# Forming the low-order weight halves of the first expert block on GpSimd instead of VectorE

A Trainium2 kernel in raw Bass, reviewed for correctness before it was run.

## The reference

~~~python
import math
import jax, jax.numpy as jnp
from jax import lax
import numpy as np
D_MODEL = 1024
BATCH = 1
SEQ = 1024
DEPTH = 1
DEC_BATCH = 8
DEC_SEQ = 16
PAST_LEN = 1024
CHUNK = 64
GMLP_CHUNK = 128
GMLP_WIDTH = D_MODEL // 2
GMLP_HEADS = 4
GMLP_HEAD_DIM = GMLP_WIDTH // GMLP_HEADS
SSM_WIDTH = D_MODEL - GMLP_WIDTH
SSM_GROUP = 16
SSM_GROUPS = SSM_WIDTH // SSM_GROUP
SSM_STATE = 64
MIX_WIDTH = GMLP_WIDTH + SSM_WIDTH
IN_WIDTH = 2 * GMLP_WIDTH + SSM_WIDTH
N_EXPERTS = 16
N_EXPERT_GROUPS = 4
EXPERTS_PER_GROUP = N_EXPERTS // N_EXPERT_GROUPS
TOP_K = 2
D_EXPERT = D_MODEL // 2
EPS = 1e-6
DT_MIN = 1e-3
DT_MAX = 1e-1
kernel_name = 'hybrid_gmlp_s5_moe_stream_step'
F32 = jnp.float32
def rmsnorm(x, g):
    xf = x.astype(F32)
    y = xf * lax.rsqrt(jnp.mean(xf * xf, axis=-1, keepdims=True) + EPS)
    return (y * g.astype(F32)).astype(x.dtype)
def gmlp_mix(uv, v_gain, w_s, b_s):
    z = jax.nn.gelu(uv.astype(F32))
    u, v = z[..., :GMLP_WIDTH], z[..., GMLP_WIDTH:]
    vc = v - jnp.mean(v, axis=-1, keepdims=True)
    vn = vc * lax.rsqrt(jnp.mean(vc * vc, axis=-1, keepdims=True) + EPS) * v_gain.astype(F32)
    bt, seq_len, _ = vn.shape
    pad = (-seq_len) % GMLP_CHUNK
    n_chunks = (seq_len + pad) // GMLP_CHUNK
    vp = jnp.pad(vn, ((0, 0), (0, pad), (0, 0)))
    vp = vp.reshape(bt, n_chunks, GMLP_CHUNK, GMLP_HEADS, GMLP_HEAD_DIM)
    pos = jnp.arange(GMLP_CHUNK)
    mask = (pos[None, :] // CHUNK) <= (pos[:, None] // CHUNK)
    w = jnp.where(mask[None], w_s.astype(F32), 0.0)
    mixed = jnp.einsum('hij,bcjhd->bcihd', w, vp) + b_s.astype(F32).T[None, None, :, :, None]
    mixed = mixed.reshape(bt, n_chunks * GMLP_CHUNK, GMLP_WIDTH)[:, :seq_len]
    return u * mixed, vn
def s5_combine(e1, e2):
    ar1, ai1, br1, bi1 = e1
    ar2, ai2, br2, bi2 = e2
    ar = ar1 * ar2 - ai1 * ai2
    ai = ar1 * ai2 + ai1 * ar2
    br = ar2 * br1 - ai2 * bi1 + br2
    bi = ar2 * bi1 + ai2 * br1 + bi2
    return (ar, ai, br, bi)
def s5_mix(u, h0_re, h0_im, a_re, a_im, log_dt, b_re, b_im, c_re, c_im, d_skip):
    a_re = a_re.astype(F32)
    a_im = a_im.astype(F32)
    dt = jnp.exp(log_dt.astype(F32))[:, None]
    mag = jnp.exp(a_re * dt)
    ang = a_im * dt
    lb_re = mag * jnp.cos(ang)
    lb_im = mag * jnp.sin(ang)
    num_re = lb_re - 1.0
    num_im = lb_im
    den = a_re * a_re + a_im * a_im
    coef_re = (num_re * a_re + num_im * a_im) / den
    coef_im = (num_im * a_re - num_re * a_im) / den
    b_re = b_re.astype(F32)
    b_im = b_im.astype(F32)
    bb_re = coef_re[..., None] * b_re - coef_im[..., None] * b_im
    bb_im = coef_re[..., None] * b_im + coef_im[..., None] * b_re
    bu_re = jnp.einsum('blgq,gpq->blgp', u, bb_re)
    bu_im = jnp.einsum('blgq,gpq->blgp', u, bb_im)
    elems = (jnp.broadcast_to(lb_re, bu_re.shape), jnp.broadcast_to(lb_im, bu_re.shape), bu_re, bu_im)
    p_re, p_im, h_re, h_im = lax.associative_scan(s5_combine, elems, axis=1)
    if h0_re is not None:
        s_re = h0_re.astype(F32)[:, None]
        s_im = h0_im.astype(F32)[:, None]
        h_re = h_re + p_re * s_re - p_im * s_im
        h_im = h_im + p_re * s_im + p_im * s_re
    y = (jnp.einsum('blgp,gqp->blgq', h_re, c_re.astype(F32))
         - jnp.einsum('blgp,gqp->blgq', h_im, c_im.astype(F32))
         + d_skip.astype(F32) * u)
    return y, h_re[:, -1], h_im[:, -1]
def moe(h, w_router, b_router, w_gate, w_up, w_down):
    logits = h.astype(F32) @ w_router.astype(F32) + b_router.astype(F32)
    scores = jax.nn.softmax(logits, axis=-1)
    n_tok = scores.shape[0]
    grouped = scores.reshape(n_tok, N_EXPERT_GROUPS, EXPERTS_PER_GROUP)
    group_score = jnp.sum(lax.top_k(grouped, TOP_K)[0], axis=-1)
    g_idx = jnp.argmax(group_score, axis=-1)
    in_group = (jnp.arange(N_EXPERTS) // EXPERTS_PER_GROUP)[None, :] == g_idx[:, None]
    vals, idx = lax.top_k(jnp.where(in_group, scores, -jnp.inf), TOP_K)
    weights = vals / jnp.sum(vals, axis=-1, keepdims=True)
    gate = jnp.sum(weights[..., None] * jax.nn.one_hot(idx, N_EXPERTS, dtype=F32), axis=1)
    y = jnp.zeros(h.shape, F32)
    for e in range(N_EXPERTS):
        he = jax.nn.silu(h @ w_gate[e]) * (h @ w_up[e])
        y = y + gate[:, e:e + 1] * (he @ w_down[e]).astype(F32)
    return y.astype(h.dtype)
def layer(x, c, h0_re, h0_im, w_ada, b_ada, g_mix, g_ffn, w_in, v_gain, w_s, b_s,
          a_re, a_im, log_dt, b_re, b_im, c_re, c_im, d_skip, w_glu, b_glu, w_out,
          w_router, b_router, w_gate, w_up, w_down):
    bt, seq_len, _ = x.shape
    mod = (jax.nn.silu(c) @ w_ada + b_ada)[:, None, :]
    shift_m, scale_m, gate_m, shift_f, scale_f, gate_f = jnp.split(mod, 6, axis=-1)
    h = rmsnorm(x, g_mix) * (1 + scale_m) + shift_m
    proj = h @ w_in
    a_out, v_rows = gmlp_mix(proj[..., :2 * GMLP_WIDTH], v_gain, w_s, b_s)
    ub = proj[..., 2 * GMLP_WIDTH:].reshape(bt, seq_len, SSM_GROUPS, SSM_GROUP).astype(F32)
    y_ssm, h_re, h_im = s5_mix(ub, h0_re, h0_im, a_re, a_im, log_dt, b_re, b_im, c_re, c_im, d_skip)
    y_ssm = jax.nn.gelu(y_ssm.reshape(bt, seq_len, SSM_WIDTH))
    b_out = y_ssm * jax.nn.sigmoid(y_ssm @ w_glu.astype(F32) + b_glu.astype(F32))
    mixed = jnp.concatenate([a_out, b_out], axis=-1).astype(x.dtype)
    x = x + gate_m * (mixed @ w_out)
    h2 = rmsnorm(x, g_ffn) * (1 + scale_f) + shift_f
    ffn = moe(h2.reshape(bt * seq_len, D_MODEL), w_router, b_router, w_gate, w_up, w_down)
    x = x + gate_f * ffn.reshape(bt, seq_len, D_MODEL)
    return x, h_re, h_im, v_rows.astype(x.dtype)
def setup_inputs(seed: int = 0) -> dict:
    key = jax.random.key(seed)
    ks = jax.random.split(key, 32)
    def nrm(k, shape, scale):
        return jax.random.normal(k, shape, F32) * scale
    n_idx = jnp.arange(SSM_STATE, dtype=F32)
    ssm_state_shape = (DEPTH, DEC_BATCH, SSM_GROUPS, SSM_STATE)
    return {
        'x_prompt': nrm(ks[0], (BATCH, SEQ, D_MODEL), 1.0),
        'x_sample': nrm(ks[1], (DEC_BATCH, DEC_SEQ, D_MODEL), 1.0),
        'c_prompt': nrm(ks[2], (BATCH, D_MODEL), 1.0),
        'c_sample': nrm(ks[3], (DEC_BATCH, D_MODEL), 1.0),
        'state_s5_re': nrm(ks[4], ssm_state_shape, 0.5),
        'state_s5_im': nrm(ks[5], ssm_state_shape, 0.5),
        'w_ada': nrm(ks[6], (DEPTH, D_MODEL, 6 * D_MODEL), 0.5 * D_MODEL ** -0.5),
        'b_ada': nrm(ks[7], (DEPTH, 6 * D_MODEL), 0.02),
        'g_norm_mix': 1.0 + nrm(ks[8], (DEPTH, D_MODEL), 0.02),
        'g_norm_ffn': 1.0 + nrm(ks[9], (DEPTH, D_MODEL), 0.02),
        'w_in': nrm(ks[10], (DEPTH, D_MODEL, IN_WIDTH), D_MODEL ** -0.5),
        'gmlp_v_gain': 1.0 + nrm(ks[11], (DEPTH, GMLP_WIDTH), 0.02),
        'gmlp_w_spatial': nrm(ks[12], (DEPTH, GMLP_HEADS, GMLP_CHUNK, GMLP_CHUNK), 0.5 * GMLP_CHUNK ** -0.5),
        'gmlp_b_spatial': 1.0 + nrm(ks[13], (DEPTH, GMLP_HEADS, GMLP_CHUNK), 0.1),
        's5_a_re': -0.5 + nrm(ks[14], (DEPTH, SSM_GROUPS, SSM_STATE), 0.01),
        's5_a_im': math.pi * n_idx + nrm(ks[15], (DEPTH, SSM_GROUPS, SSM_STATE), 0.01),
        's5_log_dt': jax.random.uniform(ks[16], (DEPTH, SSM_GROUPS), F32, math.log(DT_MIN), math.log(DT_MAX)),
        's5_b_re': nrm(ks[17], (DEPTH, SSM_GROUPS, SSM_STATE, SSM_GROUP), (2 * SSM_GROUP) ** -0.5),
        's5_b_im': nrm(ks[18], (DEPTH, SSM_GROUPS, SSM_STATE, SSM_GROUP), (2 * SSM_GROUP) ** -0.5),
        's5_c_re': nrm(ks[19], (DEPTH, SSM_GROUPS, SSM_GROUP, SSM_STATE), SSM_STATE ** -0.5),
        's5_c_im': nrm(ks[20], (DEPTH, SSM_GROUPS, SSM_GROUP, SSM_STATE), SSM_STATE ** -0.5),
        's5_d': nrm(ks[21], (DEPTH, SSM_GROUPS, SSM_GROUP), 1.0),
        's5_w_glu': nrm(ks[22], (DEPTH, SSM_WIDTH, SSM_WIDTH), SSM_WIDTH ** -0.5),
        's5_b_glu': nrm(ks[23], (DEPTH, SSM_WIDTH), 0.02),
        'w_out': nrm(ks[24], (DEPTH, MIX_WIDTH, D_MODEL), MIX_WIDTH ** -0.5),
        'w_router': nrm(ks[25], (D_MODEL, N_EXPERTS), D_MODEL ** -0.5),
        'b_router': nrm(ks[26], (N_EXPERTS,), 0.01),
        'w_gate': nrm(ks[27], (DEPTH, N_EXPERTS, D_MODEL, D_EXPERT), D_MODEL ** -0.5),
        'w_up': nrm(ks[28], (DEPTH, N_EXPERTS, D_MODEL, D_EXPERT), D_MODEL ** -0.5),
        'w_down': nrm(ks[29], (DEPTH, N_EXPERTS, D_EXPERT, D_MODEL), D_EXPERT ** -0.5),
        'g_final': 1.0 + nrm(ks[30], (D_MODEL,), 0.02),
    }
def reference(x_prompt, x_sample, c_prompt, c_sample, state_s5_re, state_s5_im,
              w_ada, b_ada, g_norm_mix, g_norm_ffn, w_in, gmlp_v_gain, gmlp_w_spatial, gmlp_b_spatial,
              s5_a_re, s5_a_im, s5_log_dt, s5_b_re, s5_b_im, s5_c_re, s5_c_im, s5_d, s5_w_glu, s5_b_glu,
              w_out, w_router, b_router, w_gate, w_up, w_down, g_final):
    xp = x_prompt
    xs = x_sample
    sp_re, sp_im, ss_re, ss_im, v_new = [], [], [], [], []
    for l in range(DEPTH):
        p = (w_ada[l], b_ada[l], g_norm_mix[l], g_norm_ffn[l], w_in[l], gmlp_v_gain[l],
             gmlp_w_spatial[l], gmlp_b_spatial[l], s5_a_re[l], s5_a_im[l], s5_log_dt[l],
             s5_b_re[l], s5_b_im[l], s5_c_re[l], s5_c_im[l], s5_d[l], s5_w_glu[l], s5_b_glu[l],
             w_out[l], w_router, b_router, w_gate[l], w_up[l], w_down[l])
        xp, hp_re, hp_im, _ = layer(xp, c_prompt, None, None, *p)
        xs, hs_re, hs_im, vs = layer(xs, c_sample, state_s5_re[l], state_s5_im[l], *p)
        sp_re.append(hp_re)
        sp_im.append(hp_im)
        ss_re.append(hs_re)
        ss_im.append(hs_im)
        v_new.append(vs)
    y_prompt = rmsnorm(xp, g_final)
    y_sample = rmsnorm(xs, g_final)
    return (y_prompt, y_sample, jnp.stack(sp_re), jnp.stack(sp_im), jnp.stack(ss_re), jnp.stack(ss_im), jnp.stack(v_new))
_drawn_inputs = setup_inputs
def setup_inputs(seed=0):
    import zlib
    import numpy as np
    out = dict(_drawn_inputs(seed))
    spreads = {}
    factors = {'g_norm_mix': 2.684,
     'gmlp_v_gain': 21.09,
     's5_a_re': 45.316,
     's5_b_glu': 21.823,
     'b_router': 4.608,
     'g_final': 21.096,
     'g_norm_ffn': 2.985}
    for name, (base, spread) in spreads.items():
        noise = np.random.default_rng([zlib.crc32(name.encode()), seed]).standard_normal(out[name].shape)
        drawn = base * np.exp(spread * noise) if base else spread * noise
        out[name] = __import__('jax').numpy.asarray(drawn.astype(out[name].dtype))
    for name, factor in factors.items():
        out[name] = (out[name] * factor).astype(out[name].dtype)
    return out
~~~

## The kernel before

This version passed the check below.

Parts that the change does not touch are left out, as marked.

~~~python
import math
from contextlib import ExitStack
import concourse.bass as bass
from concourse import mybir
ALU = mybir.AluOpType
ACT = mybir.ActivationFunctionType
AX = mybir.AxisListType
F32 = mybir.dt.float32
I32 = mybir.dt.int32
BF16 = mybir.dt.bfloat16
F32R = mybir.dt.float32r
P = 128
D = 1024
KD = D // P
SEQ, DB, DS = 1024, 8, 16
NT = (SEQ + DB * DS) // P
TP = SEQ // P
TOK = NT * P
NC = 1 + DB
CG = 32
GW = D // 2
GH = 4
KG = GW // P
SG, SQ, SS = 32, 16, 64
PR = SG // 2
L = 8
CH = TOK // L
CP = SEQ // L
SB = 2
NE, NG, EG = 16, 4, 4
DE = D // 2
KE = DE // P
TOP = 2 * P
BN = 192
REST = BN - P
STRIDE = 2 * P
MID = 160
WIDE, MIDDLE = 6, 12
XB = P
XROUNDS = (TOK - XB) // XB
EXTRA = 16
MAXB = NE + EXTRA
COLS = 2 * NE + EXTRA
LAST_AT = NE * STRIDE + EXTRA * XB
YROWS = LAST_AT + XB
AHEAD = 3
SLOTS, SLW = 2 * KE + KE, D
EPS = 1e-6
PI = math.pi
TWO_PI_HI = 6.28125
TWO_PI_MID = 0.0019340515136718750
TWO_PI_LO = 2 * math.pi - TWO_PI_HI - TWO_PI_MID
assert max((2 * TOK - k * (BN + 1)) // XB + k for k in range(2, 5)) == EXTRA and L * SQ == P and 2 * REST == P
def hybrid_step(nc, x_prompt, x_sample, c_prompt, c_sample, state_re, state_im, w_ada, b_ada, g_mix, g_ffn,
# ... lines 55 to 58 left out
    with ctx:
        def sb(name, shape, dt=F32):
            return ctx.enter_context(nc.sbuf_tensor(name, shape, dt))
        def sem(name):
            return ctx.enter_context(nc.semaphore(name))
        ctx.enter_context(nc.allow_non_contiguous_dma(reason="small parameter tables"))
        ub_d = nc.dram_tensor("ub_scratch", (GW, L, CH), F32).ap()
        y_d = nc.dram_tensor("y_scratch", (GW, L, CH), F32).ap()
        h2_d = nc.dram_tensor("h2_scratch", (TOK, D), F32).ap()
        list_d = nc.dram_tensor("list_scratch", (P, COLS), I32).ap()
        ys_d = nc.dram_tensor("expert_rows", (YROWS, D), F32).ap()
# ... lines 70 to 88 left out
        E = area("RW", 0, 2, PR, P)
        H = area("RD", 0, 2, 2, SB, CH)
# ... lines 91 to 97 left out
        U = area("RE", 0, SG, CH)
        yT = area("RA", 0, KG, L * CH)
        W = area("RF", 0, 2, PR, L + 1, SQ)
        X1 = area("RE", 0, NT, D)
        MT = area("RG", 0, SG, P)
# ... lines 103 to 129 left out
        KT = area("RE", 0, SG, P, parts=SQ)
# ... lines 131 to 141 left out
        XR = area("RB", 0, 2, D)
        OUT = area("RB", 2048, D)
        OUT_REST = area("RB", 3072, D)
# ... lines 145 to 168 left out
        WO_PIECES = [(0, 0), (0, 2), (0, 4), (0, 6), (1, 4), (1, 6), (1, 0), (1, 2)]
        SLICE_ORDER = [(kind, (pair, kh)) for pair in range(KE // 2) for kind in ("gate", "up") for kh in range(2)] \
            + [("down", f) for f in range(KE)]
        SMALL_ORDER = [(kind, q) for q in range(KD // 2) for kind in ("gate", "up")] + SLICE_ORDER[2 * KE:]
        PARTS = ((0, 0), (0, 1), (1, 0))
        EARLY = (5, 6, 7)
        YA = area("RW", 0, 4, 2, D)
# ... lines 176 to 192 left out
        LP = sb("LP", [P, 2, PR, L + 1])
        LR = sb("LR", [P, 2, PR, L])
# ... lines 195 to 233 left out
        B = [ctx.enter_context(nc.psum_tensor(f"bank{i}", [P, 512], F32)) for i in range(6)]
        V = ctx.enter_context(nc.psum_tensor("bank67", [P, 2, 512], F32))
# ... lines 236 to 248 left out
        S = {n: sem(n) for n in names}
        LDS = [sem(f"ld_slice{n}") for n in range(SLOTS)]
# ... lines 251 to 260 left out
        WSRC = {"ada": w_ada[0], "in": w_in[0], "glu": w_glu[0], "out": w_out[0]}
        SLOT_OF = {("ada", 0): 0, ("ada", 1): 1, ("ada", 2): 2, ("ada", 3): 3, ("in", 2): 1, ("in", 1): 2, ("in", 0): 1,
                   **{("ada", c): 2 for c in range(4, 12)}, ("glu", 0): 0, ("out", 0): 1, ("out", 1): 2}
        LDW = [S["ld_w0"], S["ld_w1"], S["ld_w2"], S["ld_w3"]]
        slot_at = [ring[:, 0], ring[:, 1], ring[:, 2], area("RC", 0, KD, 512)]
        LANDINGS = {item: 16 * [i for i in SLOT_OF if SLOT_OF[i] == slot].index(item) + 16 for item, slot in SLOT_OF.items()}
# ... lines 267 to 269 left out
        U_OF_STEP = [(2,), (3,), (4,), (5,), (6,), (7, 8), (9,), (10, 11)]
        MIX_OF_STEP = [(), (), (0,), (1,), (2,), (), (3, 4), (5,)]
        IN_TURN = [("u", 0), ("u", 1)] + [item for s in range(len(U_OF_STEP)) for item in
# ... lines 273 to 304 left out
        def _(sp):
# ... lines 306 to 362 left out
            def slices(e, used, order=range(SLOTS), n_places=BN):
                for n in order:
# ... lines 365 to 367 left out
                    if kind == "down":
                        sp.dma_start(w_raw[n], w_down[0, e].rearrange("a (f p) n -> p (a f) n", p=P)[:, f]).then_inc(LDS[n], 16)
                    elif n_places == XB:
                        rows_of = (w_gate if kind == "gate" else w_up)[0, e].rearrange("a (k p) n -> p (a k) n", p=P)[:, 2 * f:2 * f + 2]
                        sp.dma_start(w_raw[n].rearrange("p (k n) -> p k n", k=2), rows_of).then_inc(LDS[n], 16)
                    else:
                        w = w_gate if kind == "gate" else w_up
                        pair, kh = f
                        src = w[0, e].rearrange("a (k p) n -> p (a k) n", p=P)[:, 4 * kh:4 * kh + 4, 2 * P * pair:2 * P * pair + 2 * P]
                        sp.dma_start(w_raw[n].rearrange("p (k n) -> p k n", k=KD // 2), src).then_inc(LDS[n], 16)
            sp.wait_ge(S["wo_ps"], 2 * NT - 1)
            slices(slice(0, 1), None, (*EARLY, *range(EARLY[0])))
            sp.wait_ge(S["wo_ps"], 2 * NT)
            slices(slice(0, 1), None, range(2 * KE, SLOTS))
            sp.wait_ge(S["list_sb"], 1)
            sp.dma_start(list_d, lists[:, :]).then_inc(S["list_out"], 16)
            sp.wait_ge(S["tab_done"], 1)
            def block_weights(before, at, n_places):
                e = sp.value_load(tab[0:1, at], min_val=0, max_val=NE - 1)
                slices(bass.ds(e, 1), SLOTS * before, n_places=n_places)
            block_weights(0, slice(1, 2), TOP)
# ... lines 389 to 404 left out
            for r in range(4):
                sp.wait_ge(S[f"y_done{r}"], 16 * len(range(r, NT, 4)))
            sp.wait_ge(S["fs_out"], 64)
            sp.wait_ge(S["v_out"], 16)
        @block.gpsimd
        def _(gp):
# ... lines 411 to 421 left out
            g.memset(MT, 0.0).then_inc(S["zeroed"], 1)
            for r, (s_in, b_in) in enumerate(((state_re, b_re), (state_im, b_im))):
                gp.dma_start(bnat[:, r], b_in[0].rearrange("(g a) p q -> (a p) g q", a=2)).then_inc(S["ld_s5"], 16)
                gp.dma_start(srow[:, r], s_in[0].rearrange("b (g a) p -> (b g) (a p)", a=2)).then_inc(S["ld_s5"], 16)
# ... lines 426 to 443 left out
            for s in range(PR // SB):
# ... lines 445 to 449 left out
                for r in range(2):
# ... lines 451 to 456 left out
                    lk(g.tensor_tensor(t1, lam1, b1, ALU.mult))
                    last = g.tensor_tensor(gnat[:, r], t0, t1, ALU.subtract if r == 0 else ALU.add)
                    if r == 0:
                        lk(last)
# ... lines 461 to 466 left out
            gp.dma_start(wr[:, :, 0:NE], w_router.rearrange("(k p) n -> p k n", p=P)).then_inc(S["ld_wr"], 16)
            gp.wait_ge(S["ws_done"], 2)
            for b in range(DB):
                gp.dma_start(wS[DS * b:DS * b + DS, :, DS * b:DS * b + DS], wT[0:DS, :, 0:DS]).then_inc(S["wdiag"], 16)
            gp.wait_ge(S["v_done"], 1)
            gp.dma_start(v_new[0].rearrange("b s d -> (b s) d"), vn[:, NT - 1]).then_inc(S["v_out"], 16)
            gp.wait_ge(S["setup_sb"], 3)
            for r, (o_p, o_s) in enumerate(((sp_re, ss_re), (sp_im, ss_im))):
                gp.dma_start(o_s[0].rearrange("b (g a) p -> (b g) (a p)", a=2), fsr[:, r]).then_inc(S["fs_out"], 16)
                gp.dma_start(o_p[0, 0].rearrange("(g a) p -> g (a p)", a=2), fsr[0:PR, 2 + r]).then_inc(S["fs_out"], 16)
            gp.wait_ge(S["mix_ps"], NT)
            gp.wait_ge(S["h_done"], PR // SB)
            gp.wait_ge(S["ld_xres"], 32)
            for dst, pattern, base in ((firsts, [[P, COLS]], 0), (places, [[1, P]], 0)):
                g.iota(dst, pattern=pattern, base=base, channel_multiplier=0, allow_small_or_imprecise_dtypes=True).then_inc(S["zeroed"], 1)
            lk(g.memset(zf, 0.0))
            gp.dma_start(ys_d[NE * STRIDE:YROWS].rearrange("(p a) (b n) -> p (a b) n", p=64, n=256),
                         zf[0:64].unsqueeze(1).to_broadcast([64, (EXTRA + 1) * XB // 64 * 4, 256])).then_inc(S["ys_zero"], 16)
            main_rows = ys_d[0:NE * STRIDE].rearrange("(b n) (c m) -> n b c m", n=STRIDE, m=256)
            for ranks, n in ((slice(0, 1), BN), (slice(2, WIDE), BN), (slice(WIDE, MIDDLE), MID), (slice(MIDDLE, NE - 1), P)):
                for r in range(ranks.start, ranks.stop):
                    gp.dma_start(main_rows[n:STRIDE, r], zf[0:STRIDE - n].unsqueeze(1).to_broadcast([STRIDE - n, 4, 256])).then_inc(S["ys_zero"], 16)
            for r in (NE - 2, NE - 1):
                gp.dma_start(main_rows[0:P, r], zf[:, :].unsqueeze(1).to_broadcast([P, 4, 256])).then_inc(S["ys_zero"], 16)
            gp.wait_ge(S["h2_out0"], 16 * 5)
            gp.wait_ge(S["h2_out1"], 16 * 4)
            gp.wait_ge(S["list_sb"], 1)
            def gather_rows(columns, n):
                for h, w in ((0, P), (1, max(n - P, 2))):
                    gp.indirect_dma_start(out=XR[0:w, h], out_offset=None, in_=h2_d,
                                          in_offset=bass.IndirectOffsetOnAxis(ap=columns[h][0:w], axis=0)).then_inc(S["rows_in"], 16)
            gather_rows([lists[:, h:h + 1] for h in range(2)], BN)
            gp.wait_ge(S["list_out"], 16)
            gp.wait_ge(S["rows_in"], 32)
            gp.wait_ge(S["tab_done"], 1)
            n_blocks = gp.value_load(nblk[0:1, 0:1], min_val=NE, max_val=NE + EXTRA)
            last_block = gp.value_load(nblk[0:1, 1:2], min_val=NE - 1, max_val=NE + EXTRA - 1)
            before_last = gp.value_load(nblk[0:1, 2:3], min_val=NE - 2, max_val=NE + EXTRA - 2)
            def block_rows(i, at, n):
                gp.wait_ge(S["xt2_ps"], 2 * i)
                gp.sem_inc(S["idx_seen"], 1)
                gp.dma_start(idx[:, 0:2 if n > P else 1], list_d[:, at]).then_inc(S["idx_in"], 16)
                gp.wait_ge(S["idx_in"], 16 * i)
                gp.sem_inc(S["idx_seen"], 1)
                gather_rows([idx[:, h:h + 1] for h in range(2)], n)
                gp.wait_ge(S["rows_in"], 32 * i + 32)
            block_rows(1, slice(2, 4), TOP)
            with gp.Fori(0, 6) as c:
                block_rows(c + 2, bass.ds(2 * c + 2 * WIDE, 2), MID)
# ... lines 516 to 544 left out
        def _(act):
# ... lines 546 to 593 left out
            act.wait_ge(S["am_done"], 1)
            for at, n in ((0, 384), (384, 384), (768, 256)):
                for k in range(4, KD):
                    last = a.activation(hT[:, k, at:at + n], hT[:, k, at:at + n], ACT.Identity, scale=Am[:, k, 0:1], bias=modT[:, k, 0:1])
                last.then_inc(S["ht_sb_s"], 1)
            def v_weights_high(k):
# ... lines 600 to 690 left out
            def m_high(t, part):
                if t >= 2 and part == 0:
                    act.wait_ge(S["wo_ps"], 2 * t - 2)
                src, at = (uT, 0) if part == 0 else (bT, KG)
                a.copy(m_hi[:, t % 2, at:at + KG], src[:, :, P * t:P * t + P]).then_inc(S["mh_done"], 1)
            for n in range(16):
                j = n // 4
# ... lines 698 to 723 left out
            def logit_rows(t):
# ... lines 725 to 727 left out
                a.copy(lgT, B[2][:, P * (t % 2):P * (t % 2) + P]).then_inc(S["lg_sb"], 1)
            def high_parts(i, *slots):
                for n in slots:
                    act.wait_ge(LDS[n], 16 * i + 16)
                    a.copy(w_hi[n], w_raw[n]).then_inc(S["hi_done"], 1)
            for t in range(NT):
                act.wait_ge(S["x1_done"], t + 1)
# ... lines 735 to 868 left out
        def _(pe):
            T = nc.tensor
# ... lines 871 to 881 left out
            def modulation_turned(c):
# ... lines 883 to 885 left out
                last.then_inc(S["ada_ps"], 1)
            def spun(n, bank, rows):
                for _ in range(n):
                    T.matmul(B[bank][:, 0:rows.shape[-1]], ident[:, :], rows, start=True, stop=True)
# ... lines 890 to 1066 left out
            SPREADS = ((Af, 0), (Af, 0), (modT, 24), (modT, 24), (modT, 16), (modT, 16))
# ... lines 1068 to 1128 left out
            pe.wait_ge(S["wo_used"], 2 * NT - 2)
            spun(3, 6, bc[:, 1, 0:512])
            logits(NT - 3)
            router(NT - 2)
# ... lines 1133 to 1135 left out
            logits(NT - 1)
            pe.wait_ge(S["wo_used"], 2 * NT)
            for n in (6, 7):
                spread(n, modT, 40, gfb[:, 1], banks=4)
            spun(6, 0, bc[:, 1, 0:512])
            pe.wait_ge(S["consts"], 3)
            pe.wait_ge(S["route_dve"], 2)
            oh = ohb[:, :, :].rearrange("p t e -> p (t e)")
            T.matmul(B[3][:, 0:NT * NE], tri[:, :], oh, start=True, stop=False)
            for d in range(1, NT):
                T.matmul(B[3][:, NE * d:NT * NE], ones[:, :], oh[:, 0:(NT - d) * NE], start=False, stop=(d == NT - 1))
            for t in range(NT):
                last = T.matmul(B[2][:, 256:256 + NE], ones[:, :], oh[:, NE * t:NE * t + NE], start=(t == 0), stop=(t == NT - 1))
            last.then_inc(S["route_pe"], 1)
            pe.wait_ge(S["bc_sb"], 8)
            spun(9, 0, gfb[:, 0, 0:512])
            pe.wait_ge(S["route_dve"], 4)
            pe.wait_ge(S["std_v"], 3)
            for c in range(2 * NT):
                if c % 3 == 0:
                    pe.wait_ge(S["place_done"], c // 3 + 1)
                last = T.matmul(B[0][:, 0:2 * COLS].rearrange("p (r b) -> p r b", r=2), at_place[:, c], num[:, :, c],
                                start=(c == 0), stop=(c == 2 * NT - 1))
            last.then_inc(S["route_pe"], 1)
            spun(7, 5, gfb[:, 0, 0:512])
            pe.wait_ge(S["list_sb"], 1)
            pe.wait_ge(S["tab_done"], 1)
            last_block = pe.value_load(nblk[0:1, 1:2], min_val=NE - 1, max_val=NE + EXTRA - 1)
            before_last = pe.value_load(nblk[0:1, 2:3], min_val=NE - 2, max_val=NE + EXTRA - 2)
            def turn_rows(i, n):
                pe.wait_ge(S["rows_in"], 32 * i + 32)
                for k in range(KD):
                    last = T.transpose(B[k // 4][:, P * (k % 4):P * (k % 4) + P], XR[:, 0, P * k:P * k + P], ident[:, :])
                last.then_inc(S["xt2_ps"], 1 if n > P else 2)
                if n > P:
                    turn_rest(n - P)
            def turn_rest(w):
                for bank, first, several in rest_banks(w):
                    at = 512 // several
                    for k in range(several):
                        last = T.transpose(B[bank][:, at * k:at * k + w], XR[0:w, 1, P * (first + k):P * (first + k) + P], ident[0:w, 0:w])
                last.then_inc(S["xt2_ps"], 1)
            turn_rows(0, BN)
            spun(2, 5, gfb[:, 0, 0:512])
            def products(o, w_h, w_l, k, n, first, last):
                x = x_hl[:, k].rearrange("p r n -> p (r n)") if n == TOP else x_hl[:, k, :, 0:n]
                both = o[:, 0:2 * n] if n == TOP else o[:, 0:2 * n].rearrange("p (r n) -> p r n", r=2)
                T.matmul(both, w_h, x, start=first, stop=False)
                return T.matmul(o[:, 0:n], w_l, x_hl[:, k, 0, 0:n], start=False, stop=last)
            def down_main(i, f, at_counts):
                for m in range(2):
                    for x_low, w_low in PARTS:
                        last = T.matmul(B[4 + m][:, :], (he_l if x_low else he_h)[:, f, 0:P], (w_lo if w_low else w_hi)[8 + f][:, 512 * m:512 * m + 512],
                                        start=(f == 0 and not x_low and not w_low), stop=(f == KE - 1 and x_low == 1))
                    if f == KE - 1 and m in at_counts:
# ... lines 1191 to 1194 left out
            def small_block_on_pe(i, following):
                more = following > 0
                pe.wait_ge(S["xt2_sb"], 2 * i + 2)
                for q in range(KD // 2):
                    for m in range(2):
                        pe.wait_ge(S["lo_done"], SLOTS * i + 2 * q + m + 1)
                        for k in (2 * q, 2 * q + 1):
                            for x_low, w_low in PARTS:
                                last = T.matmul(B[m][:, :], x_hl[:, k, x_low, 0:P],
                                                (w_lo if w_low else w_hi)[2 * q + m][:, 512 * (k % 2):512 * (k % 2) + 512],
                                                start=(k == 0 and not x_low and not w_low), stop=(k == KD - 1 and x_low == 1))
                        last.then_inc(S["w_used"], 1)
# ... lines 1207 to 1224 left out
                for f in range(KE):
                    pe.wait_ge(S["lo_done"], SLOTS * i + 8 + f + 1)
                    pe.wait_ge(S["he_done"], KE * i + f + 2)
                    down_main(i, f, {0: 4}).then_inc(S["w_used"], 1)
# ... lines 1229 to 1233 left out
            def block_on_pe(i, n, following):
                rest = n - P
                pe.wait_ge(S["xt2_sb"], 2 * i + 2)
                for s in range(2 * KE):
                    pair, m, kh = s // 4, s // 2 % 2, s % 2
                    pe.wait_ge(S["lo_done"], SLOTS * i + s + 1)
                    if pair and kh == 0:
                        pe.wait_ge(S["up_done" if m else "gate_done"], KE * i + 2)
                    for k in range(KD // 2):
                        for o in range(2):
                            at = 2 * P * k + P * o
                            last = products(B[2 * m + o], w_hi[s][:, at:at + P], w_lo[s][:, at:at + P], 4 * kh + k, n,
                                            kh == 0 and k == 0, kh == 1 and k == KD // 2 - 1)
                    last.then_inc(S["w_used"], 1)
                pe.wait_ge(S["out_sb"], i + 1)
                for f in range(KE):
                    pe.wait_ge(S["lo_done"], SLOTS * i + 8 + f + 1)
                    pe.wait_ge(S["he_done"], KE * i + f + 2)
                    if rest < P:
# ... lines 1253 to 1255 left out
                    for m in range(2):
                        o = B[6 + m][:, :]
                        w_h, w_l = w_hi[8 + f][:, 512 * m:512 * m + 512], w_lo[8 + f][:, 512 * m:512 * m + 512]
                        if rest == P:
                            T.matmul(o, he_h[:, f, P:n], w_h, start=(f == 0), stop=False)
# ... lines 1261 to 1300 left out
        def _(dve):
# ... lines 1302 to 1305 left out
            def cmul(o, x, y, t):
                lk(tt(t[0], x, y[0], ALU.mult))
                lk(tt(t[1], x, y[1], ALU.mult))
                lk(tt(o[:, 0], t[0][:, 0], t[1][:, 1], ALU.subtract))
                lk(tt(o[:, 1], t[0][:, 1], t[1][:, 0], ALU.add))
            def modulation(c):
# ... lines 1312 to 1411 left out
            v.scalar_tensor_tensor(out=W[:, 1], in0=wtmp, scalar=-1.0, in1=wtmp2, op0=ALU.mult,
                                   op1=ALU.subtract).then_inc(S["tables"], 1)
            for k in range(KD):
                dve.wait_ge(S["wv_hi_done"], k + 1)
                tt(wv_lo[:, k], wv_raw[:, k], wv_hi[:, k], ALU.subtract).then_inc(S["wv_lo_done"], 1)
            def v_columns_low(t):
                dve.wait_ge(S["hmh_done"], t + 1)
                if t == 2:
                    for r in range(2):
                        dve.wait_ge(S[f"ub_out{r}"], 16 * KG // 2)
                tt(hm_low_of(t), hT[:, :, P * t:P * t + P], hm_hi[:, t % 2], ALU.subtract).then_inc(S["hml_done"], 1)
            dve.wait_ge(S["tables"], 1)
            v_columns_low(0)
# ... lines 1425 to 1431 left out
            while n < P:
                some = PR if n < SS else PR // 2
                for at in range(0, PR, some):
                    y = tuple(sincos[:, i, n.bit_length(), at:at + some].unsqueeze(2).unsqueeze(1).to_broadcast([P, 2, some, n]) for i in (1, 0))
                    t = [e_tmp[i][:, 0:2 * some * n].rearrange("p (r g n) -> p r g n", r=2, g=some) for i in range(2)]
                    cmul(E[:, :, at:at + some, n:2 * n], E[:, :, at:at + some, 0:n], y, t)
                n *= 2
            for s in range(L):
# ... lines 1440 to 1476 left out
            for s in range(PR // SB):
# ... lines 1478 to 1485 left out
                lk(tt(p1, hs, l8i, ALU.mult))
                lk(tt(mid[:, 0], p0[:, 0], p1[:, 1], ALU.subtract))
                lk(tt(mid[:, 1], p0[:, 1], p1[:, 0], ALU.add))
                dve.wait_ge(S["v5_ps"], s + 1)
# ... lines 1490 to 1494 left out
                lk(tt(p1, mid, l8i, ALU.mult))
                lk(tt(p0[:, 0], p0[:, 0], p1[:, 1], ALU.subtract))
                lk(tt(p0[:, 1], p0[:, 1], p1[:, 0], ALU.add))
                tt(fs[:, :, 1:NC, sl].rearrange("p r b g -> p r g b"), p0, vin[:, :, :, CP + 1:CH:2], ALU.add).then_inc(S["v5_used"], 1)
                lk(tt(t0[:, 0], t0[:, 0], t1[:, 1], ALU.add))
                lk(tt(t0[:, 1], t0[:, 1], t1[:, 0], ALU.subtract))
                for r in range(2):
                    for i in range(SB):
# ... lines 1503 to 1508 left out
                h = H[:, s % 2]
                lk(tt(h[:, 0, :, 1:CP + 1], t0[:, 0], t1[:, 1], ALU.subtract))
                lk(tt(h[:, 1, :, 1:CP + 1], t0[:, 1], t1[:, 0], ALU.add))
                lk(v.tensor_copy(fs[:, :, 0, sl], h[:, :, :, CP]))
# ... lines 1513 to 1524 left out
            def wo_low(piece):
                h, k = WO_PIECES[piece]
                dve.wait_ge(S["wo_hi_done"], piece + 1)
                tt(wo_lo[h][:, k:k + 2], wo_raw[h][:, k:k + 2], wo_hi[h][:, k:k + 2], ALU.subtract).then_inc(S["wo_lo_done"], 1)
            def m_low(t, part):
                dve.wait_ge(S["mh_done"], 2 * t + part + 1)
                sl = slice(P * t, P * t + P)
                lo, src, at = (u_lo, uT, 0) if part == 0 else (b_lo, bT, KG)
                tt(lo[:, :, sl], src[:, :, sl], m_hi[:, t % 2, at:at + KG], ALU.subtract).then_inc(S["ml_done"], 1)
            dve.wait_ge(S["v_out"], 16)
            for n in range(16):
# ... lines 1536 to 1551 left out
            for t in range(NT):
# ... lines 1553 to 1566 left out
                    dve.wait_ge(S[f"h2_out{t % 2}"], 16 * (t // 2))
                    dve.wait_ge(S["h2t_ps"], 2 * t - 2)
                for h in range(2):
                    sl = slice(512 * h, 512 * h + 512)
                    lk(v.scalar_tensor_tensor(out=h2r[:, t % 2, sl], in0=X1[:, t, sl], scalar=st[:, 4, t:t + 1], in1=bc[:, c, sl],
                                              op0=ALU.mult, op1=ALU.mult))
                    tt(h2r[:, t % 2, sl], h2r[:, t % 2, sl], bc[:, 2 + c, sl], ALU.add).then_inc(S["h2_rows"], 1)
                if t + 2 < NT:
                    for part in range(2):
                        m_low(t + 2, part)
            def low_parts(i, *slots):
                for n in slots:
                    dve.wait_ge(S["hi_done"], SLOTS * i + n + 1)
                    tt(w_lo[n], w_raw[n], w_hi[n], ALU.subtract).then_inc(S["lo_done"], 1)
            dve.wait_ge(S["wo_ps"], 2 * NT)
            r3 = [rt[:, n].rearrange("p (t e) -> p t e", e=NE) for n in range(16)]
            r4 = [rt[:, n].rearrange("p (g e) -> p g e", e=EG) for n in range(16)]
            g3 = [small[:, 8 + 4 * n:12 + 4 * n].rearrange("p a b -> p (a b)").rearrange("p (t g) -> p t g", g=NG) for n in range(3)]
            n9 = small[:, 0:8]
            col = lambda n: n9[:, n]
            spread = lambda x: x.unsqueeze(2).to_broadcast([P, NT, NE])
            for o in (r4[2], g3[1]):
                for i in range(4):
                    lk(v.memset(o[:, :, i], float(i)))
            for at, n in enumerate(EARLY):
                dve.wait_ge(S["hi_done"], at + 1)
                lk(tt(w_lo[n], w_raw[n], w_hi[n], ALU.subtract))
            dve.wait_ge(S["lg_done"], NT)
            dve.wait_ge(S["ld_ws"], 16 * 2)
            lk(tt(r3[0], B[3][:, 256:256 + NT * NE].rearrange("p (t e) -> p t e", e=NE),
                  brt[:, :].unsqueeze(1).to_broadcast([P, NT, NE]), ALU.add))
            lk(v.tensor_reduce(col(0), r3[0], AX.X, ALU.max))
            tt(r3[0], r3[0], spread(col(0)), ALU.subtract).then_inc(S["route_dve"], 1)
            dve.wait_ge(S["route_dve"], 1)
            def rank(o, x, t):
                for d in (1, 2, 3):
                    lk(tt(t[:, :, 0:4 - d], x[:, :, d:4], x[:, :, 0:4 - d], ALU.is_gt))
                    lk(tt(o[:, :, 0:4 - d], o[:, :, 0:4 - d], t[:, :, 0:4 - d], ALU.add))
                    lk(tt(o[:, :, d:4], o[:, :, d:4], t[:, :, 0:4 - d], ALU.subtract))
            rank(r4[2], r4[0], r4[3])
            lk(v.tensor_scalar(rt[:, 4], rt[:, 2], 1.5, None, ALU.is_lt))
            dve.wait_ge(S["std_v"], 2)
            lk(tt(rt[:, 5], rt[:, 4], rt[:, 1], ALU.mult))
            gsum = small[:, 8:12].rearrange("p a b -> p (a b)")
            lk(v.tensor_reduce(gsum, r4[5], AX.X, ALU.add))
            rank(g3[1], g3[0], g3[2])
            g1f = small[:, 12:16].rearrange("p a b -> p (a b)")
            lk(v.tensor_scalar(g1f, g1f, 0.5, None, ALU.is_lt))
            gsel = g1f.unsqueeze(2).to_broadcast([P, NT * NG, EG])
            lk(v.tensor_scalar(rt[:, 6], rt[:, 2], 0.5, None, ALU.is_lt))
            lk(tt(rt[:, 7], rt[:, 4], rt[:, 6], ALU.subtract))
            for n in (6, 7):
                lk(tt(r4[n], r4[n], gsel, ALU.mult))
# ... lines 1620 to 1636 left out
            lk(v.scalar_tensor_tensor(out=start, in0=order, scalar=float(STRIDE), in1=low_half, op0=ALU.mult, op1=ALU.add))
            lk(tt(key, cnt, room, ALU.subtract))
            over = rt[:, 5, 0:NE * XROUNDS].rearrange("p (e r) -> p e r", e=NE)
            lk(tt(over, key.unsqueeze(2).to_broadcast([P, NE, XROUNDS]), firsts[:, 0:XROUNDS].unsqueeze(1).to_broadcast([P, NE, XROUNDS]),
# ... lines 1641 to 1643 left out
            lk(v.tensor_tensor_scan(cum, shift, nb, 0.0, ALU.mult, ALU.add))
            lk(tt(shift, cum, nb, ALU.subtract))
            lk(v.scalar_tensor_tensor(out=shift, in0=shift, scalar=float(XB), in1=room, op0=ALU.mult, op1=ALU.subtract))
            lk(v.scalar_tensor_tensor(out=shift, in0=shift, scalar=float(NE * STRIDE), in1=start, op0=ALU.add, op1=ALU.subtract))
            wide = lambda x: x.unsqueeze(1).to_broadcast([P, NT, NE])
            before = B[3][:, 0:NT * NE].rearrange("p (t e) -> p t e", e=NE)
# ... lines 1650 to 1662 left out
            lk(v.tensor_copy(place, place_i))
            lk(tt(blk, pos, place, ALU.subtract))
            tt(in_block, of(firsts, COLS), by(blk, COLS), ALU.is_equal).then_inc(S["route_dve"], 1)
            dve.wait_ge(S["route_dve"], 3)
# ... lines 1667 to 1692 left out
            each = lambda x: x.unsqueeze(1).to_broadcast([1, NE, NE])
            for n, back in enumerate((0, 1, 2, 3)):
                lk(v.tensor_scalar(total[:, n:n + 1], cum[0:1, NE - 1:NE], float(NE - back), None, ALU.add))
            lk(tt(at_rank, each(order[0:1]), etab[:, :].unsqueeze(2).to_broadcast([1, NE, NE]), ALU.is_equal))
# ... lines 1697 to 1708 left out
            def columns_low(i, n):
                dve.wait_ge(S["xh_done"], 2 * i + 1)
                for m in range(2):
                    last = tt(x_hl[:, 4 * m:4 * m + 4, 1, 0:P], B[m][:, :].rearrange("p (k n) -> p k n", k=4),
                              x_hl[:, 4 * m:4 * m + 4, 0, 0:P], ALU.subtract)
                last.then_inc(S["xt2_sb"], 1 if n > P else 2)
                if n > P:
                    dve.wait_ge(S["xh_done"], 2 * i + 2)
                    for bank, k, w in rest_banks(n - P):
                        last = tt(x_hl[:, k:k + w, 1, P:n], B[bank][:, :].rearrange("p (k n) -> p k n", k=w)[:, :, 0:n - P],
                                  x_hl[:, k:k + w, 0, P:n], ALU.subtract)
                    last.then_inc(S["xt2_sb"], 1)
            def small_block_on_dve(i, following):
# ... lines 1722 to 1730 left out
                for pair in range(2):
                    dve.wait_ge(S["he_rest"], KE * i + 2 * pair + 2)
                    tt(he_l[:, 2 * pair:2 * pair + 2, 0:P], B[3 + 4 * pair][:, 0:2 * P].rearrange("p (f n) -> p f n", f=2),
                       he_h[:, 2 * pair:2 * pair + 2, 0:P], ALU.subtract).then_inc(S["he_done"], 2)
                if more:
                    columns_low(i + 1, following)
                    low_parts(i + 1, *range(8))
            def block_on_dve(i, n, following):
                rest = n - P
                for pair in range(KE // 2):
# ... lines 1741 to 1743 left out
                    for f in (2 * pair, 2 * pair + 1):
                        both_halves(gate[:, f % 2], B[f % 2], n).then_inc(S["gate_done"], 1)
                    low_parts(here[0], here[1] + 1, here[1] + 2)
                    dve.wait_ge(S["w_used"], SLOTS * i + 4 * pair + 4)
                    for f in (2 * pair, 2 * pair + 1):
                        both_halves(up[:, f % 2], B[2 + f % 2], n).then_inc(S["up_done"], 1)
                    for f in (2 * pair, 2 * pair + 1):
                        dve.wait_ge(S["up_done"], KE * i + f + 1)
                        dve.wait_ge(S["silu_done"], KE * i + f + 1)
                        full = sil[f % 2][:, 0:n]
                        tt(he_h[:, f, 0:n], full, up[:, f % 2, 0:n], ALU.mult).then_inc(S["he_full"], 1)
                        tt(full, full, up[:, f % 2, 0:n], ALU.mult).then_inc(S["he_full"], 1)
                        dve.wait_ge(S["he_full"], 2 * (KE * i + f) + 2)
                        tt(he_l[:, f, 0:n], full, he_h[:, f, 0:n], ALU.subtract).then_inc(S["he_done"], 1)
                    low_parts(here[0], here[1] + 3)
                low_parts(i + 1, 4)
                columns_low(i + 1, following)
                low_parts(i + 1, *range(5, 8))
                for m in range(2) if rest < P else ():
                    dve.wait_ge(S["rest_sb"], 2 * i + m + 1)
                    sl = slice(512 * m, 512 * m + 512)
                    last = tt(OUT_REST[0:rest, sl], B[6 + m][0:rest, :], OUT_REST[0:rest, sl], ALU.add)
                if rest < P:
                    last.then_inc(S["out_sb"], 1)
            def first_low(*slots):
                for n in slots:
                    dve.wait_ge(S["hi_done"], len(EARLY) + n + 1)
                    tt(w_lo[n], w_raw[n], w_hi[n], ALU.subtract).then_inc(S["lo_done"], 1 if n + 1 < EARLY[0] else 1 + len(EARLY))
            first_low(0, 1)
            columns_low(0, BN)
            first_low(2, 3, 4)
            lk(v.tensor_scalar(he_l[:, :, BN + REST:], ident[:, 0:REST].unsqueeze(1).to_broadcast([P, KE, REST]), 0.0, None, ALU.mult))
            last_block = dve.value_load(nblk[0:1, 1:2], min_val=NE - 1, max_val=NE + EXTRA - 1)
            before_last = dve.value_load(nblk[0:1, 2:3], min_val=NE - 2, max_val=NE + EXTRA - 2)
            block_on_dve(0, BN, TOP)
            block_on_dve(1, TOP, MID)
            with dve.Fori(0, 6) as c:
                block_on_dve(c + 2, MID, MID)
            with dve.Fori(0, 2) as c:
                small_block_on_dve(2 * c + 8, BN)
                block_on_dve(2 * c + 9, BN, BN)
            block_on_dve(12, BN, XB)
            with dve.Fori(NE - 3, before_last) as i:
                small_block_on_dve(i, BN)
            block_on_dve(before_last, BN, XB)
            small_block_on_dve(last_block, 0)
            dve.wait_ge(S["w_used"], SLOTS * last_block + 2 * KE)
            for t in range(AHEAD):
                v.tensor_scalar(last_rowsT[:, t], places[:, 0:P], last_place[:, t:t + 1], last_gate[:, t:t + 1],
                                ALU.is_equal, ALU.mult).then_inc(S["place_done"], 1)
            dve.wait_ge(S["ld_gain"], 48)
            dve.wait_ge(S["bc_sb"], 8)
            def combined(t):
                dve.wait_ge(S["comb_used"], t + 1)
                for h in range(2):
                    sl = slice(512 * h, 512 * h + 512)
                    last = tt(comb[:, t % 2, sl], B[2 * (t % 4) + h][:, :], gfb[:, 0 if t < TP else 1, sl], ALU.mult)
                last.then_inc(S["comb_taken"], 1)
                dve.wait_ge(S["comb_taken"], t + 1)
# ... lines 1803 to 1815 left out
_INS = ['x_prompt', 'x_sample', 'c_prompt', 'c_sample', 'state_s5_re', 'state_s5_im', 'w_ada', 'b_ada', 'g_norm_mix',
# ... lines 1817 to 1819 left out
_OUTS = [(1, SEQ, D), (DB, DS, D), (1, 1, SG, SS), (1, 1, SG, SS), (1, DB, SG, SS), (1, DB, SG, SS), (1, DB, DS, GW)]
def kernel(**inputs):
# ... lines 1822 to 1827 left out
    for name in _INS:
        a = _np.ascontiguousarray(inputs[name])
        arrays[f"in_{name}_dram"] = a
        args.append(nc.dram_tensor(f"in_{name}_dram", a.shape, _mybir.dt.from_np(a.dtype), kind="ExternalInput").ap())
    for i, shape in enumerate(_OUTS):
        args.append(nc.dram_tensor(f"out_{i}_dram", shape, _mybir.dt.float32, kind="ExternalOutput").ap())
    hybrid_step(nc, *args)
    r = _run(nc, [arrays], core_ids=[0])
    return tuple(r.results[0][f"out_{i}_dram"] for i in range(len(_OUTS)))
~~~

## The change

VectorE carries the routing computation, and before the change it also subtracted `w_hi` from `w_raw` for the eight gate/up slices of block 0. The change gives these subtractions to GpSimd, which is otherwise waiting at that point for the token rows and the lists. The three early slices come first, each completed through the link, and then slices 0 to 4 report on `lo_done` with the same increments as before. The PE filler after the list product grows from seven to nine matmuls to cover the gap.

~~~diff
--- before.py
+++ after.py
@@ -487,8 +487,14 @@
                 for r in range(ranks.start, ranks.stop):
                     gp.dma_start(main_rows[n:STRIDE, r], zf[0:STRIDE - n].unsqueeze(1).to_broadcast([STRIDE - n, 4, 256])).then_inc(S["ys_zero"], 16)
             for r in (NE - 2, NE - 1):
                 gp.dma_start(main_rows[0:P, r], zf[:, :].unsqueeze(1).to_broadcast([P, 4, 256])).then_inc(S["ys_zero"], 16)
+            for at, n in enumerate(EARLY):
+                gp.wait_ge(S["hi_done"], at + 1)
+                lk(g.tensor_tensor(w_lo[n], w_raw[n], w_hi[n], ALU.subtract))
+            for n in range(EARLY[0]):
+                gp.wait_ge(S["hi_done"], len(EARLY) + n + 1)
+                g.tensor_tensor(w_lo[n], w_raw[n], w_hi[n], ALU.subtract).then_inc(S["lo_done"], 1 if n + 1 < EARLY[0] else 1 + len(EARLY))
             gp.wait_ge(S["h2_out0"], 16 * 5)
             gp.wait_ge(S["h2_out1"], 16 * 4)
             gp.wait_ge(S["list_sb"], 1)
             def gather_rows(columns, n):
@@ -1156,9 +1162,9 @@
                     pe.wait_ge(S["place_done"], c // 3 + 1)
                 last = T.matmul(B[0][:, 0:2 * COLS].rearrange("p (r b) -> p r b", r=2), at_place[:, c], num[:, :, c],
                                 start=(c == 0), stop=(c == 2 * NT - 1))
             last.then_inc(S["route_pe"], 1)
-            spun(7, 5, gfb[:, 0, 0:512])
+            spun(9, 5, gfb[:, 0, 0:512])
             pe.wait_ge(S["list_sb"], 1)
             pe.wait_ge(S["tab_done"], 1)
             last_block = pe.value_load(nblk[0:1, 1:2], min_val=NE - 1, max_val=NE + EXTRA - 1)
             before_last = pe.value_load(nblk[0:1, 2:3], min_val=NE - 2, max_val=NE + EXTRA - 2)
@@ -1587,11 +1593,8 @@
             spread = lambda x: x.unsqueeze(2).to_broadcast([P, NT, NE])
             for o in (r4[2], g3[1]):
                 for i in range(4):
                     lk(v.memset(o[:, :, i], float(i)))
-            for at, n in enumerate(EARLY):
-                dve.wait_ge(S["hi_done"], at + 1)
-                lk(tt(w_lo[n], w_raw[n], w_hi[n], ALU.subtract))
             dve.wait_ge(S["lg_done"], NT)
             dve.wait_ge(S["ld_ws"], 16 * 2)
             lk(tt(r3[0], B[3][:, 256:256 + NT * NE].rearrange("p (t e) -> p t e", e=NE),
                   brt[:, :].unsqueeze(1).to_broadcast([P, NT, NE]), ALU.add))
@@ -1764,15 +1767,9 @@
                     sl = slice(512 * m, 512 * m + 512)
                     last = tt(OUT_REST[0:rest, sl], B[6 + m][0:rest, :], OUT_REST[0:rest, sl], ALU.add)
                 if rest < P:
                     last.then_inc(S["out_sb"], 1)
-            def first_low(*slots):
-                for n in slots:
-                    dve.wait_ge(S["hi_done"], len(EARLY) + n + 1)
-                    tt(w_lo[n], w_raw[n], w_hi[n], ALU.subtract).then_inc(S["lo_done"], 1 if n + 1 < EARLY[0] else 1 + len(EARLY))
-            first_low(0, 1)
             columns_low(0, BN)
-            first_low(2, 3, 4)
             lk(v.tensor_scalar(he_l[:, :, BN + REST:], ident[:, 0:REST].unsqueeze(1).to_broadcast([P, KE, REST]), 0.0, None, ALU.mult))
             last_block = dve.value_load(nblk[0:1, 1:2], min_val=NE - 1, max_val=NE + EXTRA - 1)
             before_last = dve.value_load(nblk[0:1, 2:3], min_val=NE - 2, max_val=NE + EXTRA - 2)
             block_on_dve(0, BN, TOP)
~~~

## The check

The check is the build for the chip, then a run in the instruction-level simulator with its race detector on. The run must end, and the outputs must be finite and agree with the reference within bounds. The ways it can end:

A. it passes
B. a data race: two accesses to the same memory (SBUF, PSUM or DRAM) that nothing orders, a PSUM bank conflict among them
C. a semaphore race: a wait that different increments can meet, or an increment or clear that is not ordered with a wait and can change what the wait sees
D. deadlock or hang: instructions wait on each other for ever, whether the build finds the cycle, the simulator stops, or the run times out
E. NaN or inf turns up in an output or on the way
F. wrong values: finite, but they differ from the reference by more than the check allows
G. a read of memory that was never written or still holds another tile's data, or an access out of bounds
H. the build refuses the kernel: no space, an operand or instruction that the hardware rules do not allow, or a check of the builder such as low-precision accumulation
I. the chip stops the program with an error

## The review, before the run

**`lo_done`, the main risk.** Before the change every visible increment came from one engine. VectorE ran `first_low(0, 1)`, then `first_low(2, 3, 4)`, giving 1, 2, 3, 4, 8. It then entered `block_on_dve(0, ...)`, whose `low_parts` calls continue at 9.

The totals still match: four increments of 1 plus `1 + len(EARLY)` = 4 make 8. The producers are now two engines.

GpSimd supplies the first 8. VectorE, once past `columns_low(0, BN)` and the `he_l` clear, reaches `low_parts` for slots 8 to 11 of block 0. Those only wait `hi_done` >= 9 and up, which is ScalarE progress. VectorE no longer waits for any low half of slots 0 to 4.

PE waits `lo_done` >= `SLOTS * i + s + 1`, so 1 for slot 0 and 5 for slot 4. One VectorE increment for slot 8 could meet the wait for 1 before GpSimd finishes slot 0. Four GpSimd increments plus that one make 5 while slot 4 is unfinished. The count no longer names its producer.

**Is there a hidden order?** `columns_low(0)` needs `xh_done`, which follows PE's `turn_rows(0)`. That needs `rows_in` >= 32, from gathers that GpSimd issues after the subtractions.

That is issue order only. The five `g.tensor_tensor(...).then_inc(S["lo_done"], ...)` have no `lk`, and GpSimd never waits on `lo_done` before `gather_rows`. The following waits (`h2_out0`, `h2_out1`, `list_sb`) do not cover them.

The kernel itself treats issue as weaker than completion: `lk(g.memset(zf, 0.0))` stands before the DMA that reads `zf`. The Trainium skill's GPSIMD reference likewise says that completion gates whoever waits on the semaphore and does not hold back the next Pool instruction. So the VectorE increment has no proven order after GpSimd's. On the clock GpSimd very probably finishes first, so values would likely be right, but a detector that follows ordering should object.

**Early slots 5, 6, 7.** Each has `lk`, so they are complete before slot 4's increment of 4. Safe by themselves.

**Reuse of the memory of `w_lo`.** The old early subtractions sat behind `dve.wait_ge(S["wo_ps"], 2 * NT)`, and slots 0 to 4 ran after routing. GpSimd may now write slots 0 to 4 during routing. It gets its order from `hi_done`, behind SP's `wo_ps` >= `2 * NT - 1` and ScalarE's own waits. Whether `w_lo[0:5]` shares space with routing tables is in left-out lines. This is the second doubt.

**Deadlock.** The gather now sits behind `hi_done` >= 8. If ScalarE split block 0's columns before copying slots 2 to 4, it would wait for PE, PE for `rows_in`, and GpSimd for ScalarE. The old order on VectorE, with `columns_low` between slots 1 and 2, makes this worth asking. ScalarE has time during routing and has likely finished all eight copies by then, but that order is not shown.

**Reads of `w_raw` and `w_hi`.** `hi_done` >= 1..3, then 4..8, follows the load order `(*EARLY, *range(EARLY[0]))`. The copy that raises it comes after `LDS[n]`, so raw data and high halves are written. Safe.

**Operand rules.** The subtraction reads and writes SBUF only, with equal shapes, so neither PSUM nor the shapes bar GpSimd from it. The same operands were accepted on VectorE. GpSimd already runs `tensor_tensor` here.

**Numerics.** It is the same subtraction with the same rounding target. Safe.

**PE filler.** `spun(9, 5, ...)` overwrites bank 5 with `start=True`, as the seven did, and no new reader of that bank appears. Safe.

**Least trust:** `lo_done`, raised by GpSimd for slots 0 to 4 and by VectorE from slot 8 on, with only issue order between them.

Chances: A 19%, B 12%, C 51%, D 11%, E 1%, F 2%, G 1%, H 2%, I 1%.

Forecast: C

## The result

The version failed with a semaphore race.

~~~text
SemaphoreRace: DVE (I-8352) increments semaphore 214:lo_done from 8 to 9 and is not ordered after PE (I-5008)'s wait for it >= 1, which can be met by Pool (I-1165) (incremented it to 1) and also by this update: on hardware the wait may pass after either.
~~~

## The repair

A later version passed the same check. Against the failing version:

~~~diff
--- before.py
+++ after.py
@@ -1763,18 +1763,19 @@
                 columns_low(i + 1, following)
                 low_parts(i + 1, *range(5, 8))
                 for m in range(2) if rest < P else ():
                     dve.wait_ge(S["rest_sb"], 2 * i + m + 1)
                     sl = slice(512 * m, 512 * m + 512)
                     last = tt(OUT_REST[0:rest, sl], B[6 + m][0:rest, :], OUT_REST[0:rest, sl], ALU.add)
                 if rest < P:
                     last.then_inc(S["out_sb"], 1)
             columns_low(0, BN)
+            dve.wait_ge(S["lo_done"], 2 * KE)
             lk(v.tensor_scalar(he_l[:, :, BN + REST:], ident[:, 0:REST].unsqueeze(1).to_broadcast([P, KE, REST]), 0.0, None, ALU.mult))
             last_block = dve.value_load(nblk[0:1, 1:2], min_val=NE - 1, max_val=NE + EXTRA - 1)
             before_last = dve.value_load(nblk[0:1, 2:3], min_val=NE - 2, max_val=NE + EXTRA - 2)
             block_on_dve(0, BN, TOP)
             block_on_dve(1, TOP, MID)
             with dve.Fori(0, 6) as c:
                 block_on_dve(c + 2, MID, MID)
             with dve.Fori(0, 2) as c:
                 small_block_on_dve(2 * c + 8, BN)
~~~

## Why

**What the change broke.** `lo_done` is a running count, and each reader takes a number on it as the name of a slot. PE waits with `pe.wait_ge(S["lo_done"], SLOTS * i + s + 1)`, so in block 0 it waits for 1 before slot 0 and for 5 before slot 4. This works only while the increments arrive in slot order.

Before the change every printed increment came from VectorE: `first_low` gave the first 8, then `low_parts` continued in program order. The change leaves `low_parts` on VectorE and moves the first 8 to GpSimd:

`g.tensor_tensor(w_lo[n], w_raw[n], w_hi[n], ALU.subtract).then_inc(S["lo_done"], 1 if n + 1 < EARLY[0] else 1 + len(EARLY))`

With `EARLY[0]` equal to 5, that is four increments of 1 and one of 4. The total is still 8; the order between the two engines is gone.

**How the message comes about.** GpSimd raises the count from 0 to 1 after slot 0. PE's wait for >= 1 is its wait for slot 0 of block 0. VectorE's first increment is the one from 8 to 9, made after it has passed `columns_low(0, BN)` and entered `block_on_dve(0, BN, TOP)`.

In the simulated run GpSimd had finished, so the value was already 8. But VectorE waited for nothing that proves those five subtractions complete. The shown part of `low_parts` waits only for `hi_done`, which follows the high-half copies. VectorE's update was also unordered after PE's wait, so PE's wait could be met by either engine.

VectorE does depend on GpSimd indirectly: `columns_low` follows the turned rows, which follow `rows_in`, raised by gathers that GpSimd issues after the subtractions. The five that report on `lo_done` have no `lk`, and GpSimd does not wait on `lo_done` before gathering. The path orders VectorE behind the issue of the subtractions, not their completion.

The wait for 5 has the same weakness. GpSimd's four ones plus one VectorE increment make 5 while slot 4 is unfinished. The tool's message names the wait for 1.

**The repair.** It adds one line after `columns_low(0, BN)`:

`dve.wait_ge(S["lo_done"], 2 * KE)`

`KE` is `DE // P` = 512 / 128 = 4, so VectorE waits for 8. Until then only GpSimd has raised the count, so the 8 can mean only that all five reporting subtractions are complete. The three early ones precede them through `lk`. VectorE's first increment then always makes 9, and PE's waits for 1 to 8 can be met only by GpSimd.

This cures the fault, since the count again names its slots. One wait was enough for the check: the shown increments after it come from VectorE, in its program order. The version with this line passed the same check.

**What had no part.** `spun(9, 5, gfb[:, 0, 0:512])`, the operands of the subtractions and the move of the early slots are the same in the failing version and in the repaired version that passed. Two other suspicions, memory shared with routing tables and a cycle through `hi_done`, are closed for this check by that pass.

**Not settled.** The lines between the head of the `pair` loop in `block_on_dve` and the gate copies are left out. The message implies a `low_parts` call there ahead of any wait that follows PE's wait for 1, but the call itself is not printed.

## On a chip

It could do harm, though the window is probably narrow: if a GpSimd subtraction were still running when VectorE raised `lo_done`, PE could multiply with an unfinished `w_lo` slot and produce wrong values without an error. The Trainium skill's GPSIMD reference supports the possibility, since a Pool instruction's completion does not hold back the next one and a core may go on while others still write. That the gathers, row turns and copies in between would normally hide it is a judgement from the code, not run on a chip.

## The review in hindsight

The review forecast the right letter for the right cause. The deciding step was to ask who raises `lo_done` after the move, and then to test the numbers: "One VectorE increment for slot 8 could meet the wait for 1 before GpSimd finishes slot 0." That is the wait the tool named. It also followed the indirect path through `rows_in` and rejected it because the subtractions carry no `lk`, instead of taking issue order for completion.

One step was firmer than the printed code allows. The review says VectorE reaches `low_parts` for slots 8 to 11 and that those only wait for `hi_done`. The definition of `here` and the lines before the gate copies are left out, and a `w_used` wait ahead of the first call would have ordered VectorE's increment after PE's wait for 1. The message shows that no such order held.

## What to carry to other kernels

When work moves to another engine, list every semaphore it increments and check whether the old engine still increments the same one. A matching total is not enough: a wait that takes a running count as the name of one slot, and that the next producer's increment could meet in place of a lower one, needs each lower increment proved complete before the next producer adds its own. Follow the proof to a completion, not to the place in a queue, and where it is missing let the second producer first wait for the first producer's full count, and check that nothing else can make that count and that the new wait closes no cycle.
